# A change to a kernel

A Trainium2 kernel in raw Bass. Each change is traced through the code before it is run; then its result is given, and at the end why.

## The inputs

From the reference program:

~~~python
D_MODEL = 1024
BATCH = 1
SEQ = 1024
DEPTH = 1
GMLP_WIDTH = 512
GMLP_GROUPS = 8
GMLP_HEAD = GMLP_WIDTH // GMLP_GROUPS
CHUNK = 128
S5_WIDTH = 256
S5_GROUP_CH = 16
S5_GROUPS = S5_WIDTH // S5_GROUP_CH
S5_STATE = 64
P_TOTAL = 2 * GMLP_WIDTH + S5_WIDTH + 2 * D_MODEL
N_EXPERTS = 16
CAPACITY_FACTOR = 2
EXPERT_FF = 2048
EPS = 1e-6
HEAD_DIM = 128
HEADS_PER_GROUP = 4
DILATION_GROUPS = ((128, 1), (512, 4), (2048, 16))
N_GROUPS = 3
ATT_WIDTH = HEADS_PER_GROUP * HEAD_DIM
QKV_WIDTH = N_GROUPS * ATT_WIDTH
BAND_BLOCK = 128
LRU_WIDTH = D_MODEL
LRU_BLOCKS = 16
LRU_BLOCK_DIM = LRU_WIDTH // LRU_BLOCKS
CONV_WIDTH = 4
LRU_C = 8.0
N_BRANCHES = 2
NORM_EPS = 1e-6
NEG_INF = -1e30
SPLIT_SIZES = (QKV_WIDTH, QKV_WIDTH, QKV_WIDTH, ATT_WIDTH, LRU_WIDTH, LRU_WIDTH, N_BRANCHES * D_MODEL)
IN_WIDTH = 3 * QKV_WIDTH + ATT_WIDTH + 2 * LRU_WIDTH + N_BRANCHES * D_MODEL
_drawn_inputs = setup_inputs
def setup_inputs(seed=0):
    out = dict(first_inputs(seed))
    for name, value in second_inputs(seed + 1).items():
        if name != "x":
            out[name + "_2"] = value
    return out
def setup_inputs(seed=0):
    import zlib
    import numpy as np
    out = dict(_drawn_inputs(seed))
    spreads = {}
    factors = {'norm1_g': 3.227,
     'b_gate': 8.0,
     'gmlp_ln_g': 6.155,
     'gmlp_ln_b': 5.856,
     's5_lam_re': 200.0,
     's5_lam_im': 24.304,
     's5_log_dt': 79.424,
     's5_b_re': 149.784,
     's5_b_im': 140.304,
     's5_c_re': 172.504,
     's5_c_im': 107.4,
     's5_b_glu': 23.855,
     'norm2_g': 4.029,
     'final_g': 2.755,
     'b_mod_2': 4.299,
     'g_pre_2': 3.155,
     'conv_b_2': 6.723,
     'b_rg_2': 64.0,
     'b_ig_2': 64.0,
     'g_post_2': 11.455}
    for name, (base, spread) in spreads.items():
        noise = np.random.default_rng([zlib.crc32(name.encode()), seed]).standard_normal(out[name].shape)
        drawn = base * np.exp(spread * noise) if base else spread * noise
        out[name] = __import__('jax').numpy.asarray(drawn.astype(out[name].dtype))
    for name, factor in factors.items():
        out[name] = (out[name] * factor).astype(out[name].dtype)
    return out
~~~

## The kernel

This version passes the check below. Parts that the changes do not touch are left out, as marked.

~~~python
from contextlib import ExitStack
import numpy as np
import concourse.bass as bass
from concourse import mybir
F32 = mybir.dt.float32
F32R = mybir.dt.float32r
I32 = mybir.dt.int32
U32 = mybir.dt.uint32
ALU = mybir.AluOpType
ACT = mybir.ActivationFunctionType
AX = mybir.AxisListType
N_TOK = 1024
D = 1024
N_EXPERTS = 16
EPS = 1e-6
# ... lines 16 to 75 left out
    def then_inc(self, sem, by):
        return self
def counted(*args, **kwargs):
    return Counted()
class Engine:
    def __init__(self, signals, real):
        self.s, self.real, self.met, self.end = signals, real, {}, ("", 0)
    def wait_ge(self, sem, value):
        if self.met.get(sem, 0) < value:
            self.met[sem] = value
            if self.real is not None:
                self.real.wait_ge(self.s.handle(sem), value)
    def at(self, *key):
        if self.real is not None and key not in self.s.known:
            raise KeyError(key)
        return self.s.known.get(key, ("", 0))
    def inc(self, name, *key):
        sem = self.s.count(name, 1, (name, *key))
        self.end = self.s.known[(name, *key)]
        return sem, 1
    def dma(self, name, *key):
        sem = self.s.count(name, 16, (name, *key))
        name = self.s.known[(name, *key)][0]
        if name not in self.s.dmas:
            self.s.dmas.append(name)
        return sem, 16
    def mark(self, *key):
        self.s.known[key] = self.end
    def last(self):
        return self.end
    def step(self):
        return self.inc(self.STEP, self.s.values.get(self.STEP, 0))
    def evict(self, b, *key, of=None):
        name = f"bank{b}_free"
        fill = self.at(*of)[1] if of else self.met[f"bank{b}_full"]
        assert (name, fill) not in self.s.emptied, (name, fill, key)
        self.s.emptied.add((name, fill))
        self.s.count(name, 1, (name, self.s.values.get(name, 0)))
        self.end = (name, fill)
        if key:
            self.mark(*key)
        return self.s.handle(name), 1
class TensorEngine(Engine):
# ... lines 119 to 125 left out
    def fill(self, b, *key):
        self.s.fills[b] += 1
        name = f"bank{b}_full"
        self.s.count(name, 1, key)
        self.end = self.s.known[key]
        return self.s.handle(name), 1
# ... lines 132 to 165 left out
class Tiles:
# ... lines 167 to 170 left out
        self.bank = [ctx.enter_context(nc.psum_tensor(f"bank{i}", [128, 512], F32)) for i in range(8)]
# ... lines 172 to 176 left out
    def sb(self, name, word, shape, dt=F32):
        size = 1
# ... lines 179 to 200 left out
        self.r1 = sb("r1", const + 1968, [128, 8])
# ... lines 202 to 233 left out
    def first(self):
# ... lines 235 to 270 left out
        self.rows = self.dram("scr_rows", [1024, 1024])
# ... lines 272 to 296 left out
        self.last = (sb("e_last_h", z + 6144, [128, 1024], F32R), sb("e_last_l", z + 7168, [128, 1024], F32R))
# ... lines 298 to 344 left out
        self.o_w = (sb("o_wh", hid, [128, 8, 1024], F32R), sb("o_wl", hid + 8192, [128, 8, 1024], F32R))
        self.o_s = [(sb(f"o_h{i}", spl + 2048 * i, [128, 8, 128], F32R),
                     sb(f"o_l{i}", spl + 1024 + 2048 * i, [128, 8, 128], F32R)) for i in range(2)]
        self.o_raw = [sb(f"o_raw{i}", y + at, [128, 2048]) for i, at in enumerate((20440, 18392))] + self.b_raw
        self.o_junk = sb("o_junk", spl + 4096, [128, 1024])
        self.o_post = sb("o_post", spl + 5120, [128, 1024])
        self.o_x = [sb(f"o_x{i}", y + 16384 + 1024 * i, [128, 1024]) for i in range(2)]
        self.o_r = [sb(f"o_r{i}", y + 18432 + 1024 * i, [128, 1024]) for i in range(2)]
def shaped(a, k):
    return a.rearrange("p (k n) -> p k n", k=k)
def then(e):
    e.wait_ge(*e.last())
    return e
def three(e, out, a, b, first, last):
    e.matmul(out, a[0], b[0], start=first, stop=False)
    e.matmul(out, a[0], b[1], start=False, stop=False)
    return e.matmul(out, a[1], b[0], start=False, stop=last)
# ... lines 362 to 365 left out
def dve_rsqrt(e, ms, root, inv, tmp, out, ready):
    e.wait_ge(*e.at(*ready))
    e.reciprocal(inv, root).then_inc(*e.step())
    then(e).tensor_tensor(tmp, inv, inv, ALU.mult).then_inc(*e.step())
    then(e).scalar_tensor_tensor(tmp, tmp, -0.5, ms, ALU.mult, ALU.mult).then_inc(*e.step())
    then(e).scalar_tensor_tensor(out, tmp, 1.5, inv, ALU.add, ALU.mult).then_inc(*e.step())
# ... lines 372 to 383 left out
def w_tile(high, low, s, k, size=2048):
    return shaped(high[s][:, 0:size], k), shaped(low[s][:, 0:size], k)
def pe_channels(e, t, b, w, cols, hid, half, n_k, key, ready=None, behind=None):
    tok = slice(512 * half, 512 * half + 512)
    e.wait_ge(*e.free(b))
    for kk in range(n_k):
# ... lines 390 to 397 left out
    for kk in range(n_k):
# ... lines 399 to 403 left out
        for half in range(2):
# ... lines 405 to 445 left out
    e.activation(T(9), T(7), ACT.Sin, scale=0.5).then_inc(*e.step())
    e.activation(T(10), T(1), ACT.Tanh, scale=0.5).then_inc(*e.inc("s5_functions"))
# ... lines 448 to 563 left out
    e.activation(si, ph, ACT.Sin, scale=SIN_TURN).then_inc(*e.step())
    e.activation(ka, ph, ACT.Sin, scale=0.5 * SIN_TURN).then_inc(*e.inc("s5_table", b))
# ... lines 566 to 588 left out
def act_s5_turn(e, t, b):
    for d, bk in ((0, S5_BANKS[0]), (1, S5_BANKS[1])):
# ... lines 591 to 595 left out
        e.activation(t.win[:, d, :, 128:192], src[:, :, 0:64], ACT.Copy,
                     scale=-1.0).then_inc(*e.evict(bk, "s5_win", b, d))
# ... lines 598 to 704 left out
    for kk in range(4):
        turn(0, kk)
    for kk in range(8):
# ... lines 708 to 712 left out
    for kk in range(8):
# ... lines 714 to 719 left out
        ct, ab, half, b = slot // 4, slot // 2 % 2, slot % 2, slot // 8
# ... lines 721 to 751 left out
        for half in range(2):
# ... lines 753 to 790 left out
def act_first(e, t):
# ... lines 792 to 802 left out
    def square(i):
# ... lines 804 to 806 left out
        e.activation(t.a_junk[:, (0, 1, 0, 0, 1, 0)[i], :], t.a_x[:, i, :], ACT.Square,
                     accum_out=st[:, 0, i:i + 1]).then_inc(*e.inc("x_squared", i))
    def root(half):
        cols = slice(4 * half, 4 * half + 4)
# ... lines 811 to 813 left out
        at = slice(1024 * part, 1024 * part + 1024)
        e.wait_ge(*e.at(f"w1_part{part}_in"))
        e.activation(t.a_wh[0][:, at], t.a_raw[0][:, at], ACT.Copy).then_inc(*e.inc("w1_round", 0, part))
    def high(half, kk):
# ... lines 818 to 820 left out
        e.activation(t.a_hid[0][:, kk, 512 * half:512 * half + 512], t.bank[b][:, :], ACT.Identity,
                     scale=p["norm1_g"][:, kk:kk + 1]).then_inc(*e.inc("hid_high", half, kk))
# ... lines 823 to 828 left out
    def scale(i):
# ... lines 830 to 854 left out
    for kk in range(8):
# ... lines 856 to 862 left out
        ct, ab, half, b = slot // 4, slot // 2 % 2, slot % 2, slot // 8
# ... lines 864 to 884 left out
        for half in range(2):
# ... lines 886 to 904 left out
        for half in range(2):
# ... lines 906 to 923 left out
def dve_first(e, t):
# ... lines 925 to 937 left out
        cols = slice(4 * half, 4 * half + 4)
# ... lines 939 to 951 left out
        at = slice(1024 * part, 1024 * part + 1024)
# ... lines 953 to 956 left out
    def low(half, kk):
        b, at = 4 + kk % 4, slice(512 * half, 512 * half + 512)
        e.wait_ge(*e.at("pc_in"))
        e.wait_ge(*e.at("hid_high", half, kk))
        e.scalar_tensor_tensor(t.a_hid[1][:, kk, at], t.bank[b][:, :], p["norm1_g"][:, kk:kk + 1],
                               t.a_hid[0][:, kk, at].bitcast(F32), ALU.mult,
                               ALU.subtract).then_inc(*e.evict(b, "hid_made", half, kk, of=("x_turned", half, kk)))
# ... lines 964 to 1017 left out
    then(e).tensor_scalar(st[:, 2, :], mv[:, :, 1], EPS, None, ALU.add).then_inc(*e.inc("v_mean"))
# ... lines 1019 to 1036 left out
    def turn_br_a(kt):
        for half in range(2):
            b, tok = 4 + (2 * kt + half) % 4, slice(512 * half, 512 * half + 512)
            e.wait_ge(*e.at("ba_high", kt, half))
            e.tensor_tensor(t.ba[1][:, kt, tok], t.bank[b][:, :], t.ba[0][:, kt, tok].bitcast(F32),
                            ALU.subtract).then_inc(*e.evict(b, "ba_made", kt, half, of=("ba_turned", kt, half)))
# ... lines 1043 to 1059 left out
        for half in range(2):
            e.wait_ge(*e.at("glu_made", ct, half))
    e.tensor_tensor(t.y_s[:, :, :], t.y_s[:, :, :], t.y_g[:, :, :], ALU.mult).then_inc(*e.inc("y_gated"))
def sp_first(e, t):
# ... lines 1064 to 1083 left out
    for slot in range(32):
        ct, ab, half, n = slot // 4, slot // 2 % 2, slot % 2, slot % 4
# ... lines 1086 to 1090 left out
        e.dma_start(t.sig1[ct, half, ab], t.a_sig[n][:, :]).then_inc(*e.dma(f"sig_out{n}", "first", slot))
# ... lines 1092 to 1106 left out
def act_round_up(e, t, j):
# ... lines 1108 to 1113 left out
    e.activation(t.a_wh[s][:, 0:1536], t.a_raw[i % 2][:, 0:1536], ACT.Copy).then_inc(*e.inc("w2_round", i))
# ... lines 1115 to 1119 left out
def act_round_out(e, t, j):
# ... lines 1121 to 1123 left out
    e.activation(t.a_wo[0][:, :, 256 * j:256 * j + 256], shaped(t.a_raw[i % 2], 8),
                 ACT.Copy).then_inc(*e.inc("w2_round", i))
def dve_low_out(e, t, j):
    i, cols = W2_OUT[j], slice(256 * j, 256 * j + 256)
# ... lines 1128 to 1131 left out
def pe_out(e, t):
    banks = lambda n, b: 4 * (1 - b) + n % 4
    def branch(n, b):
        ct, half = n // 2, n % 2
        j, bk = ct // 2, banks(n, b)
        wt = w_tile(t.a_wh, t.a_wl, j % 2, 6, 1536)
        cols, tok = slice(128 * (ct % 2), 128 * (ct % 2) + 128), slice(512 * half, 512 * half + 512)
# ... lines 1139 to 1144 left out
        for kk in ks:
            rows = [a[:, kk, tok] for a in t.ba] if b else [a[:, kk - 4, tok] for a in t.bb_]
            m = three(e, t.bank[bk][:, :], [a[:, kk, cols] for a in wt], rows, kk == ks[0], kk == ks[-1])
        m.then_inc(*e.fill(bk, "branch", n, b))
# ... lines 1149 to 1156 left out
    def route(tt):
        s = tt % 2
        for j in range(2):
# ... lines 1160 to 1162 left out
            four_transposes(e, t, b, [t.xg[s][:, 512 * j + 128 * i:512 * j + 128 * i + 128] for i in range(4)]
                            ).then_inc(*e.fill(b, "xg_turned", tt, j))
    def logits(tt):
# ... lines 1166 to 1169 left out
        for kk in range(8):
# ... lines 1171 to 1173 left out
        m.then_inc(*(e.fill(7, "logits", tt) if tt == 7 else e.inc("logits", tt)))
    for tt in range(8):
        s = tt % 2
        for half in range(2):
# ... lines 1178 to 1185 left out
            m.then_inc(*e.fill(b, "out", tt, half))
# ... lines 1187 to 1196 left out
    m.then_inc(*e.fill(4, "scores_turned"))
    for half in range(2):
        e.wait_ge(*e.at("mod_made", 4 + half))
        e.wait_ge(*e.free(half))
        e.matmul(t.bank[half][:, :], t.k["ones"], t.acc[:, 2048 + 512 * half:2560 + 512 * half], start=True,
                 stop=True).then_inc(*e.fill(half, "post_summed", half))
# ... lines 1203 to 1207 left out
    m.then_inc(*e.fill(6, "mod_summed"))
# ... lines 1209 to 1212 left out
    m.then_inc(*e.fill(4, "best_turned"))
# ... lines 1214 to 1219 left out
def act_out(e, t):
    st = t.stat
    def split_merged(tt, k0=0, k1=8):
        if tt < 8:
            s = tt % 2
            merged_after(e, tt, k1)
            e.activation(t.mt[s][0][:, k0:k1, :], t.m_t[:, k0:k1, 128 * tt:128 * tt + 128],
                         ACT.Copy).then_inc(*e.inc("merged_high", tt, k0))
# ... lines 1228 to 1237 left out
    def route(tt):
        s = tt % 2
        for j in range(2):
# ... lines 1241 to 1246 left out
            e.activation(t.h2_t[s][:, 4 * j:4 * j + 4, :], t.bank[b][:, :].rearrange("p (k n) -> p k n", n=128),
                         ACT.Copy).then_inc(*e.evict(b, "h2_made", tt, j))
    for tt in range(8):
# ... lines 1250 to 1252 left out
        col = lambda i: st[:, i, tt:tt + 1]
        e.wait_ge(*e.at("x1_half", tt, 1))
        e.wait_ge(*e.at("branch", 15, 1))
        then(e).activation(t.sq[:, :], t.x_slot[tt % 2][:, :], ACT.Square,
                           accum_out=col(8)).then_inc(*e.inc("x1_squared", tt))
        e.wait_ge(*e.at("x1_mean", tt))
        e.activation(col(10), col(9), ACT.Sqrt).then_inc(*e.inc("x1_root", tt))
    route(7)
    for half in range(2):
        e.wait_ge(*e.at("post_summed", half))
        e.wait_ge(*e.at("merged_split", 7, 7))
        e.activation(t.mod_post[:, 512 * half:512 * half + 512], t.bank[half][:, :],
                     ACT.Copy).then_inc(*e.evict(half, "post_taken", half))
def dve_out(e, t):
# ... lines 1267 to 1277 left out
    for n in range(16):
        s = n % 2
        (ga, gb), (ba, bb) = t.a_gate[s], (n % 4, 4 + n % 4)
        for ab in range(2):
            e.wait_ge(*e.at(f"gate_in{s}{ab}", "first", n))
# ... lines 1283 to 1296 left out
        j, kk = 2 * (i // 16) + i % 2, i // 2 % 8
# ... lines 1298 to 1309 left out
    for tt in range(8):
# ... lines 1311 to 1315 left out
        for half in range(2):
# ... lines 1317 to 1330 left out
        col = lambda i: st[:, i, tt:tt + 1]
        e.wait_ge(*e.at("x1_squared", tt))
        e.tensor_scalar(col(9), col(8), 1.0 / D, EPS, ALU.mult, ALU.add).then_inc(*e.inc("x1_mean", tt))
# ... lines 1334 to 1337 left out
        then(e).tensor_scalar(t.xr[s][:, :], xg[:, :], col(13), None, ALU.mult).then_inc(*e.inc("row_made", tt))
    E, ki, sc, best, at, pick = t.r_tiles, t.r_ki, t.r_sc, t.r_best, t.r_at, t.r_pick
# ... lines 1340 to 1351 left out
    halves = lambda a: a.rearrange("p (h i n) -> p h i n", h=2, n=16)
    for half in range(2):
        then(e).tensor_tensor(E[:, 5, :].rearrange("p (i h n) -> p h i n", h=2, n=16)[:, half, :, :],
                              halves(E[:, 1, :])[:, half, :, :],
# ... lines 1356 to 1399 left out
def sp_out(e, t):
# ... lines 1401 to 1414 left out
    def load_gates(n):
        if n < 16:
# ... lines 1417 to 1421 left out
            for q in range(4):
                e.wait_ge(*e.at(f"sig_out{q}", "first", 28 + q))
            for ab in range(2):
                e.dma_start(t.a_gate[s][ab][:, :], t.sig1[n // 2, n % 2, ab]
                            ).then_inc(*e.dma(f"gate_in{s}{ab}", "first", n))
# ... lines 1427 to 1432 left out
    at = 4
# ... lines 1434 to 1462 left out
    for tt in range(8):
# ... lines 1464 to 1473 left out
        e.dma_start(t.rows[128 * tt:128 * tt + 128, :], t.xr[s][:, :]).then_inc(*e.dma(f"rows_out{s}", tt))
# ... lines 1475 to 1497 left out
def act_round_expert(e, t, i):
    if i < N_E_TILES:
# ... lines 1500 to 1502 left out
        e.activation(t.e_wh[s][:, 0:2048], t.e_raw[slot][:, 0:2048], ACT.Copy).then_inc(*e.inc("e_round", i))
# ... lines 1504 to 1510 left out
def pe_experts(e, t):
    def turn_rows(x):
        for j in range(2):
# ... lines 1514 to 1516 left out
            four_transposes(e, t, b, [t.e_rows[:, 512 * j + 128 * i:512 * j + 128 * i + 128] for i in range(4)]
                            ).then_inc(*e.fill(b, "rows_turned", x, j))
    def up_products(i, bank, x, kh, key):
# ... lines 1520 to 1525 left out
        for j in range(4):
            kk = 4 * kh + j
            m = three(e, t.bank[bank][:, :], [a[:, kk, :] for a in t.e_x], [a[:, j, :] for a in wt], kk == 0, kk == 7)
        m.then_inc(*(e.fill(bank, *key) if kh else e.inc("e_half", i)))
        e.mark("e_spent", i)
    def down_products(i, s, j):
# ... lines 1532 to 1538 left out
        for jj in range(2):
            kk = 2 * j + jj
            for n, (a, q) in enumerate(((t.hh, 0), (t.hh, 1), (t.hl, 0))):
                for half in range(2):
                    m = e.matmul(t.bank[4 + half][:, :], a[h][:, kk, :], wt[q][:, jj, 512 * half:512 * half + 512],
                                 start=(fq == 0 and kk == 0 and n == 0), stop=(fq == 3 and kk == 3 and n == 2))
                    if fq == 3 and kk == 3 and n == 2:
                        m.then_inc(*e.fill(4 + half, "down", s // 4, half))
# ... lines 1547 to 1549 left out
    def turn_hidden(s):
# ... lines 1551 to 1553 left out
        four_transposes(e, t, b, [t.e_hid[h][:, 128 * i:128 * i + 128] for i in range(4)]
                        ).then_inc(*e.fill(b, "hid_turned", s))
# ... lines 1556 to 1573 left out
def act_experts(e, t):
    def turn_rows(x):
        for j in range(2):
# ... lines 1577 to 1579 left out
            e.activation(t.e_x[0][:, 4 * j:4 * j + 4, :], t.bank[6 + j][:, :].rearrange("p (k n) -> p k n", n=128),
                         ACT.Copy).then_inc(*e.inc("e_x_high", x, j))
    def turn_hidden(s):
# ... lines 1583 to 1585 left out
        e.activation(t.hh[h][:, :, :], t.bank[b][:, :].rearrange("p (k n) -> p k n", n=128),
                     ACT.Copy).then_inc(*e.inc("hh_high", s))
# ... lines 1588 to 1590 left out
    for s in range(N_STEPS + 1):
# ... lines 1592 to 1609 left out
        if s:
# ... lines 1611 to 1615 left out
            if s == N_STEPS:
                for half in range(2):
                    e.wait_ge(*e.at("down", done, half))
                    e.activation(t.last[0][:, 512 * half:512 * half + 512], t.bank[4 + half][:, :], ACT.Identity,
                                 scale=t.gate[:, done:done + 1]).then_inc(*e.inc("last_high", half))
            elif (s - 1) % 4 == 3:
                for half in range(2):
# ... lines 1623 to 1625 left out
                    e.activation(t.e_y[:, 512 * half:512 * half + 512], t.bank[4 + half][:, :], ACT.Identity,
                                 scale=t.gate[:, done:done + 1]).then_inc(*e.evict(4 + half, "y_made", done, half))
def dve_experts(e, t):
    def turn_rows(x):
        for j in range(2):
            e.wait_ge(*e.at("e_x_high", x, j))
            e.tensor_tensor(t.e_x[1][:, 4 * j:4 * j + 4, :], t.bank[6 + j][:, :].rearrange("p (k n) -> p k n", n=128),
                            t.e_x[0][:, 4 * j:4 * j + 4, :].bitcast(F32),
                            ALU.subtract).then_inc(*e.evict(6 + j, "e_x", x, j, of=("rows_turned", x, j)))
    def turn_hidden(s):
        h, b = s % 2, 6 + s % 2
        e.wait_ge(*e.at("hh_high", s))
        e.tensor_tensor(t.hl[h][:, :, :], t.bank[b][:, :].rearrange("p (k n) -> p k n", n=128),
                        t.hh[h][:, :, :].bitcast(F32),
                        ALU.subtract).then_inc(*e.evict(b, "h_made", s, of=("hid_turned", s)))
    turn_rows(0)
    for s in range(N_STEPS + 1):
# ... lines 1643 to 1662 left out
        if s:
# ... lines 1664 to 1667 left out
            if s == N_STEPS:
                done = N_EXPERTS - 1
                for half in range(2):
                    cols = slice(512 * half, 512 * half + 512)
                    e.wait_ge(*e.at("last_high", half))
                    e.scalar_tensor_tensor(t.last[1][:, cols], t.bank[4 + half][:, :], t.gate[:, done:done + 1],
                                           t.last[0][:, cols].bitcast(F32), ALU.mult,
                                           ALU.subtract).then_inc(*e.evict(4 + half, "last_made", half,
                                                                      of=("down", done, half)))
def dve_last_rows(e, t):
    at = t.stat[:, 0:2, :]
# ... lines 1679 to 1687 left out
def pool_experts(e, t):
    def gather(x):
        if x < N_EXPERTS:
# ... lines 1691 to 1697 left out
            e.indirect_dma_start(t.e_rows[:, :], None, t.rows,
# ... lines 1699 to 1739 left out
def act_round_w(e, t, i):
# ... lines 1741 to 1750 left out
    e.activation(t.b_wh[s][:, 0:2048], t.b_raw[s][:, 0:2048], ACT.Copy).then_inc(*e.inc("w_round", i))
# ... lines 1752 to 1775 left out
def pe_turn_second(e, t, half, kk):
# ... lines 1777 to 1780 left out
    four_transposes(e, t, b, [t.b_s[4 * half + j][:, 128 * kk:128 * kk + 128] for j in range(4)]
                    ).then_inc(*e.fill(b, "b_turned", half, kk))
# ... lines 1783 to 1787 left out
def act_turn_second(e, t, half, behind):
    cols = slice(512 * half, 512 * half + 512)
    for kk in range(9):
        if kk < 8 and kk % 2 == 0:
# ... lines 1792 to 1794 left out
            e.activation(t.b_tmp[kk % 3][:, :], t.bank[b][:, :], ACT.Identity, scale=t.scale2[:, kk:kk + 1],
                         bias=t.shift2[:, kk:kk + 1]).then_inc(*e.evict(b, "b_shifted", half, kk))
        if kk > 0:
            e.wait_ge(*e.at("b_shifted", half, kk - 1))
            e.activation(t.b_hid[0][:, kk - 1, cols], t.b_tmp[(kk - 1) % 3][:, :],
                         ACT.Copy).then_inc(*e.inc("b_high", half, kk - 1))
        behind(kk)
def dve_turn_second(e, t, half, behind):
    cols = slice(512 * half, 512 * half + 512)
    for kk in range(10):
# ... lines 1805 to 1816 left out
def pe_place(e, t, i, part):
    e.wait_ge(*e.at("places_made"))
    for half in range(2):
        b, cols = PLACE_BANKS[i][half], slice(512 * half, 512 * half + 512)
# ... lines 1821 to 1825 left out
        m = e.matmul(t.bank[b][:, :], t.places[:, i, :], t.last[part][:, cols], start=part == 0, stop=part == 1)
        if part:
            m.then_inc(*e.fill(b, "placed", i, half))
def dve_add_placed(e, t, i):
    x = t.b_x1[i]
    for half in range(2):
        b, cols = PLACE_BANKS[i][half], slice(512 * half, 512 * half + 512)
# ... lines 1833 to 1843 left out
def act_square_rows(e, t, i, which):
# ... lines 1845 to 1853 left out
    e.activation(out[:, :], (t.b_x1, t.b_t)[which][i][:, :], ACT.Square,
                 accum_out=t.stat[:, which, i:i + 1]).then_inc(*e.inc("b_squared", i, which))
def act_scale_root(e, t, half):
    cols = slice(4 * half, 4 * half + 4)
    e.wait_ge(*e.at("b_mean", half))
    e.activation(t.stat[:, 4, cols], t.stat[:, 3, cols], ACT.Sqrt).then_inc(*e.inc("b_root", half))
def dve_scale(e, t, half):
    cols = slice(4 * half, 4 * half + 4)
    at = lambda n: t.stat[:, n, cols]
    e.wait_ge(*e.at("b_squared", 4 * half + 3, 0))
    e.wait_ge(*e.at("b_squared", 4 * half + 3, 1))
    e.tensor_scalar(at(2), at(0), 1.0 / D, EPS, ALU.mult, ALU.add).then_inc(*e.step())
    e.tensor_scalar(at(3), at(1), 1.0 / D, None, ALU.mult).then_inc(*e.step())
    then(e).scalar_tensor_tensor(at(3), at(2), EPS, at(3), ALU.mult, ALU.add).then_inc(*e.inc("b_mean", half))
    dve_rsqrt(e, *(at(n) for n in range(3, 8)), ("b_root", half))
# ... lines 1869 to 1873 left out
def act_scale(e, t, half):
    e.wait_ge(*e.at("b_rsqrt", half))
    for i in range(4 * half + 2, 4 * half + 4):
        e.activation(t.b_s[i][:, :], t.b_t[i][:, :], ACT.Copy, scale=t.stat[:, 7, i:i + 1]).then_inc(*e.step())
    e.mark("b_scaled_act", half)
def attention_units():
# ... lines 1880 to 1885 left out
        at = len(units)
# ... lines 1887 to 1895 left out
    return [(u, behind.get(i, [])) for i, u in enumerate(units)]
# ... lines 1897 to 1914 left out
def pe_second(e, t):
# ... lines 1916 to 1921 left out
    for kk in range(4):
        pe_turn_second(e, t, 0, kk)
    def first_head(half, behind):
# ... lines 1925 to 1928 left out
        for kk in range(8):
            e.wait_ge(*e.at("b_hid", half, kk))
            for which in range(2):
                m = three(e, t.bank[2 * which + half][:, :], [a[:, kk, 128 * which:128 * which + 128] for a in wt],
                          [a[:, kk, 512 * half:512 * half + 512] for a in t.b_hid], kk == 0, kk == 7)
                if kk == 7:
                    m.then_inc(*e.fill(2 * which + half, "qk", 0, which, half))
# ... lines 1936 to 1939 left out
        for i, at in ((5, 3), (6, 7), (7, 7)):
# ... lines 1941 to 1950 left out
    def scores(n):
# ... lines 1952 to 1954 left out
        for i in range(8):
            b, col, lo = 4 + i // 2, 256 * (i % 2), 0 if (i, 0) in blocks else 128
            ks = slice(128 * i - 128 + lo, 128 * i + 128)
            e.wait_ge(*e.at("qk_made", n, 1, 1))
            e.wait_ge(*e.free(b))
            m = three(e, t.bank[b][:, col + lo:col + 256], [x[:, 128 * i:128 * i + 128] for x in q],
                      [x[:, ks] for x in k], True, True)
            if i % 2:
                m.then_inc(*e.fill(b, "scores", n, i // 2))
    def turn(n, part):
        blocks = part_blocks(n, part)
        if blocks:
# ... lines 1967 to 1969 left out
            four_transposes(e, t, b, [t.t_s[:, q, 128 * j:128 * j + 128] for q, j in blocks]
                            ).then_inc(*e.fill(b, "p_turned", n, part))
    def turn_values(n):
        for j, b in enumerate(value_banks(n)[1]):
# ... lines 1974 to 1976 left out
            four_transposes(e, t, b, [t.t_vt[:, 128 * i:128 * i + 128] for i in range(4 * j, 4 * j + 4)]
                            ).then_inc(*e.fill(b, "v_turned", n, j))
    def read(n, half):
        blocks, k = blocks_of(n // 4), 2 * (n % 2)
        for q in range(4 * half, 4 * half + 4):
# ... lines 1982 to 1992 left out
            if q % 2:
                m.then_inc(*e.fill(b, "o_read", n, q // 2))
    for u, steps in attention_units():
        tile, first, last = unit_tile(u)
# ... lines 1997 to 2001 left out
        elif u[0] == "qk":
            n, half, which = u[1:]
            pe_channels(e, t, 2 * which + half, wt, slice(128 * which, 128 * which + 128), t.b_hid, half, 8,
                        ("qk", n, which, half), ("b_hid", half))
        elif u[0] == "values":
            n, half = u[1:]
            pe_channels(e, t, value_banks(n)[0][half], wt, slice(128 * (n % 2), 128 * (n % 2) + 128), t.b_hid, half, 8,
                        ("v", n, half), behind=behind_values if u == ("values", 1, 0) else None)
        else:
            j, half = u[1:]
            pe_channels(e, t, 2 * (j % 2) + half, wt, slice(128 * (j % 2), 128 * (j % 2) + 128), t.b_hid, half, 8,
                        ("ag", j, half))
        if last:
            e.mark("w_spent", tile)
        for step in steps:
# ... lines 2017 to 2025 left out
def act_second(e, t):
# ... lines 2027 to 2031 left out
        if kk in (5, 6):
# ... lines 2033 to 2038 left out
    def exps(n):
        blocks = blocks_of(n // 4)
        a, nm = t.t_a[2 * (n % 2):2 * (n % 2) + 2], t.t_nm[:, n % 2, :]
        for h in range(2):
            e.wait_ge(*e.at("maxima", n, h))
            for q in range(4 * h, 4 * h + 4):
                lo = 0 if (q, 0) in blocks else 128
                e.activation(t.t_s[:, q, lo:256], t.t_s[:, q, lo:256], ACT.Exp, scale=ATT_SCALE, bias=nm[:, q:q + 1],
                             accum_out=a[h][:, q % 4, 129:130]).then_inc(*e.step())
            e.mark("exps", n, h)
    def turn(n, part):
        blocks = part_blocks(n, part)
        if blocks:
# ... lines 2052 to 2054 left out
            e.activation(t.t_p[part][0][:, 0:len(blocks), :],
                         t.bank[4 + part][:, 0:128 * len(blocks)].rearrange("p (t n) -> p t n", n=128),
                         ACT.Copy).then_inc(*e.inc("p_high", n, part))
    def turn_values(n):
        for j, b in enumerate(value_banks(n)[1]):
# ... lines 2060 to 2062 left out
            e.activation(value_part(t, n, j, 0), t.bank[b][:, :].rearrange("p (t n) -> p t n", n=128),
                         ACT.Copy).then_inc(*e.inc("v_high", n, j))
    def read(n, half):
        k = 2 * (n % 2) + half
        for j in range(2):
# ... lines 2068 to 2071 left out
            e.activation(t.t_a[k][:, 2 * j:2 * j + 2, 0:128], read_bank(t, b)[:, :, 0, :],
                         ACT.Copy).then_inc(*e.step())
            e.mark("a_begun", n, 2 * half + j)
    def values(n, half):
# ... lines 2076 to 2079 left out
        e.activation(half_of(t.t_vt, r, half), t.bank[b][:, :].rearrange("p (l r) -> p r l", r=r),
                     ACT.Copy).then_inc(*e.evict(b, "vt_made", n, half))
    for u, steps in attention_units():
        tile, first, last = unit_tile(u)
# ... lines 2084 to 2095 left out
        if first and tile:
            act_round_w(e, t, tile + 1)
        if u[0] == "qk":
            n, half, which = u[1:]
            r = STRIDE[n // 4]
            size = 512 // r
# ... lines 2102 to 2104 left out
            e.activation(qk_part(t, n, which, half, 0), t.bank[2 * which + half][:, :].rearrange(
                "p (l r) -> p r l", r=r), ACT.Copy).then_inc(*e.inc("qk_high", n, which, half))
# ... lines 2107 to 2117 left out
        for step in steps:
# ... lines 2119 to 2130 left out
def half_of(tile, r, half):
    size = 512 // r
    return tile[:, :].rearrange("p (r l) -> p r l", r=r)[:, :, size * half:size * half + size]
# ... lines 2134 to 2139 left out
def dve_second(e, t):
# ... lines 2141 to 2155 left out
    def maxima(n):
# ... lines 2157 to 2159 left out
        for i in range(1, 8, 2):
# ... lines 2161 to 2166 left out
            for q in (i - 1, i):
                col, lo = 256 * (q % 2), 0 if (q, 0) in blocks else 128
                mask = t.k["pair"] if g == 2 else t.k["band"][:, lo:256]
                m = e.tensor_tensor_reduce(t.t_s[:, q, lo:256], t.bank[b][:, col + lo:col + 256], mask, 1.0, -3.0e38,
# ... lines 2171 to 2177 left out
    def turn(n, part):
        blocks = part_blocks(n, part)
        if blocks:
            high, low = (x[:, 0:len(blocks), :] for x in t.t_p[part])
            e.wait_ge(*e.at("p_high", n, part))
            e.tensor_tensor(low, t.bank[4 + part][:, 0:128 * len(blocks)].rearrange("p (t n) -> p t n", n=128),
                            high.bitcast(F32), ALU.subtract).then_inc(*e.evict(4 + part, "p_made", n, part,
                                                                             of=("p_turned", n, part)))
    def turn_values(n):
        for j, b in enumerate(value_banks(n)[1]):
            e.wait_ge(*e.at("v_high", n, j))
            e.tensor_tensor(value_part(t, n, j, 1), t.bank[b][:, :].rearrange("p (t n) -> p t n", n=128),
                            value_part(t, n, j, 0).bitcast(F32),
                            ALU.subtract).then_inc(*e.evict(b, "v_made", n, j, of=("v_turned", n, j)))
    def read(n, half):
        k = 2 * (n % 2) + half
        for j in range(2):
# ... lines 2195 to 2197 left out
            e.tensor_tensor(out, read_bank(t, b)[:, :, 1, :], out, ALU.add).then_inc(
                *e.evict(b, "a_made", n, 2 * half + j, of=("o_read", n, 2 * half + j)))
    for u, steps in attention_units():
        tile, first, last = unit_tile(u)
        if u == ("qk", 0, 0, 0):
            e.wait_ge(*e.at("b_t_out0", 3))
        if u == ("values", 0, 0):
# ... lines 2205 to 2213 left out
            dve_rsqrt(e, st[:, 2, :], st[:, 3, :], st[:, 4, :], st[:, 5, :], t.r1[:, :], ("r1_root",))
# ... lines 2215 to 2218 left out
        if first and tile:
            dve_low_w(e, t, tile + 1)
        if u[0] == "qk":
# ... lines 2222 to 2224 left out
            e.tensor_tensor(qk_part(t, n, which, half, 1), t.bank[b][:, :].rearrange("p (l r) -> p r l", r=r),
                            qk_part(t, n, which, half, 0).bitcast(F32),
                            ALU.subtract).then_inc(*e.evict(b, "qk_made", n, which, half, of=("qk", n, which, half)))
        for step in steps:
# ... lines 2229 to 2237 left out
def sp_second(e, t):
# ... lines 2239 to 2255 left out
    for u, steps in attention_units():
        tile, first, last = unit_tile(u)
        if u == ("qk", 0, 1, 0):
            sp_load_w(e, t, 2)
        if first and tile:
# ... lines 2261 to 2266 left out
        for step in steps:
# ... lines 2268 to 2288 left out
    for engine in ("pe", "act", "dve"):
# ... lines 2290 to 2295 left out
        for half in range(2):
# ... lines 2297 to 2302 left out
def pe_lru_gates(e, t, ct):
    for half in range(2):
        tok = slice(512 * half, 512 * half + 512)
# ... lines 2306 to 2308 left out
        for n, (w, x) in enumerate(((0, 0), (0, 1), (1, 0))):
            for k in range(2):
                b, rows = 4 + 2 * half + k, slice(64 * k, 64 * k + 64)
                m = e.matmul(t.bank[b][:, :], t.l_wgs[w][rows, :], t.l_cvs[x][rows, tok], start=n == 0, stop=n == 2)
                if n == 2:
                    m.then_inc(*e.fill(b, "lru_gate", ct, half, k))
def act_lru_gates(e, t, ct):
    rt, it, at, tt = t.l_t
    if ct:
        e.wait_ge(*e.at("lru_made", ct - 1))
    for half in range(2):
        for k in range(2):
            b, tok = 4 + 2 * half + k, slice(512 * half, 512 * half + 512)
            own, other = slice(64 * k, 64 * k + 64), slice(64 - 64 * k, 128 - 64 * k)
# ... lines 2323 to 2329 left out
    then(e).activation(at[:, :], rt[:, :], ACT.Exp, scale=t.decay[:, ct:ct + 1]).then_inc(*e.inc("lru_a", ct))
    e.wait_ge(*e.at("lru_a", ct))
    e.activation(rt[:, :], rt[:, :], ACT.Tanh, scale=t.decay[:, ct:ct + 1]).then_inc(*e.inc("lru_th", ct))
    e.activation(tt[:, :], at[:, :], ACT.Square).then_inc(*e.inc("lru_sq", ct))
    e.wait_ge(*e.at("lru_q", ct))
    e.activation(tt[:, :], tt[:, :], ACT.Sqrt, scale=-1.0, bias=t.k["tiny"]).then_inc(*e.inc("lru_root", ct))
def dve_lru_gates(e, t, ct):
    rt, it, at, tt = t.l_t
# ... lines 2338 to 2350 left out
def pe_lru(e, t):
    for ct in range(8):
# ... lines 2353 to 2355 left out
        for which in range(2):
            for half in range(2):
                pe_channels(e, t, 2 * which + half, wt, slice(128 * which, 128 * which + 128), t.b_hid, half, 8,
# ... lines 2359 to 2364 left out
    for slot in range(32):
        ct, which, half, b = slot // 4, slot // 2 % 2, slot % 2, slot % 4
        tile = 28 + ct
        e.wait_ge(*e.at("w_split", tile))
        pe_channels(e, t, b, w_tile(t.b_wh, t.b_wl, tile % 2, 8), slice(128 * which, 128 * which + 128), t.b_hid,
# ... lines 2370 to 2374 left out
        if slot in turns:
# ... lines 2376 to 2379 left out
            four_transposes(e, t, b, [t.mix[:, j, :] for j in range(4)]).then_inc(*e.fill(b, "mix_turned", i))
def act_lru(e, t):
    p = t.p
    for ct in range(8):
        tile, s = 20 + ct, ct % 2
        act_round_w(e, t, tile + 1)
        for which in range(2):
            for half in range(2):
# ... lines 2388 to 2390 left out
                if which == 0:
                    if ct >= 2:
                        e.wait_ge(*e.at("conv_made", ct - 2))
                    e.activation(t.l_u[s][:, 3 + 512 * half:515 + 512 * half], t.bank[b][:, :],
                                 ACT.Copy).then_inc(*e.evict(b, "u_made", ct, half))
# ... lines 2396 to 2400 left out
                if which == 0 and half == 1:
                    if ct >= 2:
                        e.wait_ge(*e.at("lru_iu", ct - 2))
                    then(e).activation(t.l_cv[s][:, :], t.l_u[s][:, 3:1027], ACT.Identity,
                                       scale=p["conv_w"][:, ct:ct + 1],
# ... lines 2406 to 2412 left out
        e.activation(t.l_cvs[0][:, :], t.l_cv[s][:, :], ACT.Copy).then_inc(*e.inc("cv_high", ct))
        e.wait_ge(*e.at(f"l_wg_in{s}", ct))
        e.activation(t.l_wgs[0][:, :], t.l_wg[s][:, :], ACT.Copy).then_inc(*e.inc("wg_high", ct))
    mixes, turns = mix_slots()
    for slot in range(32):
# ... lines 2418 to 2426 left out
        if slot in turns:
            i = turns[slot]
            e.wait_ge(*e.at("gated2", i))
            e.activation(t.m_ba[0][:, :, 128 * i:128 * i + 128], t.g_in[i % 2][:, :, :],
                         ACT.Copy).then_inc(*e.inc("m_ba_high", i))
        if slot in mixes:
            i = mixes[slot]
            e.wait_ge(*e.at("mix_top", i))
            e.activation(t.sm[:, 1, :, :], t.sm[:, 1, :, :], ACT.Exp, scale=ATT_SCALE).then_inc(*e.inc("mix_exp", i))
        if slot == 30:
            act_round_pab(e, t, 0)
def dve_lru(e, t):
# ... lines 2439 to 2455 left out
    for slot in range(32):
# ... lines 2457 to 2460 left out
        if slot in turns:
            i = turns[slot]
            b, tok, g = 4 + i % 4, slice(128 * i, 128 * i + 128), t.g_in[i % 2]
# ... lines 2464 to 2509 left out
def sp_lru(e, t):
# ... lines 2511 to 2517 left out
    def load_heads(i):
        if i < 8:
            rows = slice(128 * i, 128 * i + 128)
# ... lines 2521 to 2523 left out
            e.dma_start(t.a_in[:, :, :], t.scr_heads[rows]).then_inc(*e.dma("a_in", i))
            if i >= 2:
                e.wait_ge(*e.at("m_ba", i - 2))
            e.dma_start(t.g_in[i % 2][:, :, :], t.scr_g[:, :, rows].rearrange("k p n -> p k n")
# ... lines 2528 to 2535 left out
        ct, which, half, n = slot // 4, slot // 2 % 2, slot % 2, slot % 4
# ... lines 2537 to 2553 left out
def act_round_pab(e, t, i):
# ... lines 2555 to 2557 left out
    e.activation(t.b_wh[s][:, 0:1536], t.b_raw[s][:, 0:1536], ACT.Copy).then_inc(*e.inc("pab_round", i))
# ... lines 2559 to 2565 left out
        e.wait_ge(*e.at("m_ba", 7))
    else:
        e.wait_ge(*e.at("pab_split", 4 + j))
    e.dma_start(t.o_raw[j][:, :], t.ins["w_o"][j]).then_inc(*e.dma(f"raw{j}_in", "wo", j))
def act_round_wo(e, t, j, free):
    e.wait_ge(*e.at(f"raw{j}_in", "wo", j))
    e.wait_ge(*e.at(*free))
    e.activation(t.o_w[0][:, :, 256 * j:256 * j + 256], shaped(t.o_raw[j], 8),
                 ACT.Copy).then_inc(*e.inc("wo_round", j))
def dve_low_wo(e, t, j):
    cols = slice(256 * j, 256 * j + 256)
    e.wait_ge(*e.at("wo_round", j))
    e.tensor_tensor(t.o_w[1][:, :, cols], shaped(t.o_raw[j], 8), t.o_w[0][:, :, cols].bitcast(F32),
                    ALU.subtract).then_inc(*e.inc("wo_split", j))
def out_parts(i):
    size = 256 if i == 0 else 512
    return size, [(2 * (i % 2) + j * size // 512, size * j) for j in range(1024 // size)]
def pe_up(e, t):
    def branch(n, which):
        half, bk, tile = n % 2, 4 * which + n % 4, n // 2
        wt = w_tile(t.b_wh, t.b_wl, tile % 2, 12, 1536)
        rows = t.p_l if which else t.m_ba
        tok, size = slice(512 * half, 512 * half + 512), 8 if which else 4
        e.wait_ge(*e.at("pab_split", tile))
        e.wait_ge(*e.free(bk))
        e.wait_ge(*e.at("m_ba", 7))
        for kk in range(size):
            if which:
                e.wait_ge(*e.at("p_l", kk))
            m = three(e, t.bank[bk][:, :], [a[:, 4 * which + kk, :] for a in wt], [a[:, kk, tok] for a in rows],
                      kk == 0, kk == size - 1)
        m.then_inc(*e.fill(bk, "up2", n, which))
    for n in range(4):
        branch(n, 0)
    for n in range(16):
        if n >= 4:
            branch(n, 0)
        branch(n, 1)
        if n % 2:
            e.mark("pab_spent", n // 2)
    for i in range(8):
        s = i % 2
        size, parts = out_parts(i)
        for b, at in parts:
            e.wait_ge(*e.at("o_split", i))
            e.wait_ge(*e.free(b))
            e.wait_ge(*e.at("wo_split", min(3, (at + size - 1) // 256)))
            for kk in range(8):
                m = three(e, t.bank[b][:, at % 512:at % 512 + size], [a[:, kk, :] for a in t.o_s[s]],
                          [a[:, kk, at:at + size] for a in t.o_w], kk == 0, kk == 7)
            if (at + size) % 512 == 0:
                m.then_inc(*e.fill(b, "out2", i, at // 512))
def act_up(e, t):
    for kk in range(8):
        e.wait_ge(*e.at("merge", 31))
        e.wait_ge(*e.at("lru_made", 7))
        e.activation(t.p_l[0][:, kk, :], t.lru[:, kk, :], ACT.Copy).then_inc(*e.inc("p_lh", kk))
        if kk == 1:
            act_round_pab(e, t, 1)
    def split_out(i):
        if i < 8:
            e.wait_ge(*e.at("o_made", 14 + i // 4))
            if i >= 2:
                e.wait_ge(*e.at("out2", i - 2, 1))
            e.activation(t.o_s[i % 2][0][:, :, :], t.p_o[:, :, 128 * i:128 * i + 128],
                         ACT.Copy).then_inc(*e.inc("o_high", i))
    for n in range(16):
        if n % 2 and n // 2 + 2 < 8:
            act_round_pab(e, t, n // 2 + 2)
        if n == 14:
            split_out(0)
            act_round_wo(e, t, 0, ("up2", 14, 1))
            act_round_wo(e, t, 1, ("up2", 14, 1))
    for j in (2, 3):
        act_round_wo(e, t, j, ("up2", 15, 1))
    st = t.stat
    for i in range(8):
        split_out(i + 1)
        col = lambda n: st[:, n, i:i + 1]
        for half in range(2):
            e.wait_ge(*e.at("out2", i, half))
            e.wait_ge(*e.at("o_made", 14))
# ... lines 2648 to 2653 stand in the diff
    for kk in range(8):
        e.wait_ge(*e.at("p_lh", kk))
        e.tensor_tensor(t.p_l[1][:, kk, :], t.lru[:, kk, :], t.p_l[0][:, kk, :].bitcast(F32),
                        ALU.subtract).then_inc(*e.inc("p_l", kk))
        if kk == 1:
            dve_low_pab(e, t, 1)
    def split_out(i):
        if i < 8:
            e.wait_ge(*e.at("o_high", i))
            e.wait_ge(*e.at("o_made", 14 + i // 4))
            high, low = t.o_s[i % 2]
# ... lines 2665 to 2677 left out
                              ALU.add).then_inc(*e.inc("o_made", n))
        if n % 2 and ct + 2 < 8:
            dve_low_pab(e, t, ct + 2)
        if n == 14:
            split_out(0)
            dve_low_wo(e, t, 0)
            dve_low_wo(e, t, 1)
    for j in (2, 3):
        dve_low_wo(e, t, j)
    st = t.stat
    for i in range(8):
# ... lines 2689 to 2708 stand in the diff
        if n < 16:
            s = n % 2
            e.wait_ge(*e.at("merge", 31))
            if n < 2:
                e.wait_ge(*e.at("w_spent", 34 + s))
            else:
                e.wait_ge(*e.at("o_made", n - 2))
            for q in range(4):
                e.wait_ge(*e.at(f"m_sig_out{q}", 28 + q))
            for ab in range(2):
                e.dma_start(t.p_gate[s][ab][:, :], t.sig2[n // 2, n % 2, ab]
# ... lines 2720 to 2725 left out
        if n % 2 and n // 2 + 4 < 8:
            sp_load_pab(e, t, n // 2 + 4)
        if n == 11:
            for j in range(4):
                sp_load_wo(e, t, j)
    def load_x(i):
        if i < 8:
            s = i % 2
            e.wait_ge(*e.at("up2", 15, 1))
            e.wait_ge(*e.at("o_made", 15))
# ... lines 2736 to 2742 stand in the diff
    e.wait_ge(*e.at("post_out"))
# ... lines 2744 to 2751 stand in the diff
def tensor_program(e, t):
    pe_first(e, t)
    pe_out(e, t)
    pe_experts(e, t)
    pe_second(e, t)
    pe_lru(e, t)
    pe_up(e, t)
def scalar_program(e, t):
    act_first(e, t)
    act_out(e, t)
# ... lines 2762 to 2788 left out
        for engine, run in ((TensorEngine, tensor_program), (ScalarEngine, scalar_program),
                            (VectorEngine, vector_program), (PoolEngine, pool_program),
                            (SyncEngine, sync_program)):
# ... lines 2792 to 2826 left out
def _tiles(w, cols, n_k):
    w = np.asarray(w).reshape(n_k, 128, -1)
    out = np.empty((len(cols), 128, n_k, len(cols[0])), np.float32)
    for i, cc in enumerate(cols):
# ... lines 2831 to 2852 left out
    cols = [ar(1024, 1280)]
# ... lines 2854 to 2881 left out
    cols = []
# ... lines 2883 to 2899 left out
def kernel(**inputs):
# ... lines 2901 to 2907 left out
    out = nc.dram_tensor("out_0_dram", (1, N_TOK, D), F32, kind="ExternalOutput").ap()
# ... lines 2909 to 2911 left out
~~~

## The check

Each version is built for the chip and then run in the instruction-level simulator with its race detector on. The run must end, and the outputs must be finite and agree with the reference within bounds. A version can fail by a data race, a semaphore race, a deadlock, NaN or inf, wrong values, a read of memory that it has not written, or a refusal by the build. The simulator fills memory that was never written with NaN and refuses most reads of bytes that still belong to an earlier tile. The race detector takes semaphore waits and drains, with what follows from them, as order. Queue order serves between TensorE's matmuls and transposes, except in the row-tile case below; on another engine it does not order a compute instruction's write after an earlier compute instruction's read, whatever the distance. It also counts as data races, when nothing orders them, two engines on one PSUM bank and 32-partition quadrant, reads included; two matmuls from different row tiles of one tiling mode into one bank and quadrant; and two Pool instructions in which different Q7 cores both read or both write the same 16 partitions, the cores being counted from each operand's start partition. A wait on an engine's compute instruction covers its earlier compute instructions. Most reads of SBUF or PSUM bytes last written under another tensor's name are refused, padding included.

## Change 1, to the kernel above

~~~diff
--- before.py
+++ after.py
@@ -2648,6 +2648,10 @@
             e.wait_ge(*e.at("o_made", 15))
             then(e).activation(t.o_junk[:, 512 * half:512 * half + 512], t.bank[2 * (i % 2) + half][:, :], ACT.Square,
                                accum_out=col(half)).then_inc(*e.inc("o_squared", i, half))
+            if half == 0:
+                e.wait_ge(*e.at(f"o_x_in{i % 2}", i))
+                e.activation(t.o_x[i % 2][:, :], t.o_x[i % 2][:, :], ACT.Copy,
+                             scale=t.r1[:, i:i + 1]).then_inc(*e.inc("o_x_scaled", i))
         e.wait_ge(*e.at("o_mean", i))
         e.activation(col(4), col(3), ACT.Sqrt).then_inc(*e.inc("o_root", i))
 def dve_up(e, t):
@@ -2689,20 +2693,23 @@
         split_out(i + 1)
         s = i % 2
         col = lambda n: st[:, n, i:i + 1]
+        halves = [slice(512 * half, 512 * half + 512) for half in range(2)]
+        e.wait_ge(*e.at("post_in"))
+        if i >= 2:
+            e.wait_ge(*e.at(f"out_stored{s}", i - 2))
+        for half, cols in enumerate(halves):
+            e.wait_ge(*e.at("out2", i, half))
+            e.tensor_tensor(t.o_r[s][:, cols], t.bank[2 * s + half][:, :], t.o_post[:, cols],
+                            ALU.mult).then_inc(*e.step())
+        e.wait_ge(*e.at("o_squared", i, 0))
         e.wait_ge(*e.at("o_squared", i, 1))
         e.tensor_tensor(col(2), col(0), col(1), ALU.add).then_inc(*e.step())
         then(e).tensor_scalar(col(3), col(2), 1.0 / D, EPS, ALU.mult, ALU.add).then_inc(*e.inc("o_mean", i))
         dve_rsqrt(e, *(col(n) for n in range(3, 8)), ("o_root", i))
-        then(e).wait_ge(*e.at("post_in"))
-        if i >= 2:
-            e.wait_ge(*e.at(f"out_stored{s}", i - 2))
-        for half in range(2):
-            cols = slice(512 * half, 512 * half + 512)
-            e.scalar_tensor_tensor(t.o_r[s][:, cols], t.bank[2 * s + half][:, :], col(7), t.o_post[:, cols], ALU.mult,
-                                   ALU.mult).then_inc(*e.evict(2 * s + half, of=("out2", i, half)))
-        e.wait_ge(*e.at(f"o_x_in{s}", i))
-        then(e).scalar_tensor_tensor(t.o_r[s][:, :], t.o_x[s][:, :], t.r1[:, i:i + 1], t.o_r[s][:, :], ALU.mult,
-                                     ALU.add).then_inc(*e.inc("result", i))
+        then(e).wait_ge(*e.at("o_x_scaled", i))
+        for half, cols in enumerate(halves):
+            e.scalar_tensor_tensor(t.o_r[s][:, cols], t.o_r[s][:, cols], col(7), t.o_x[s][:, cols], ALU.mult,
+                                   ALU.add).then_inc(*e.evict(2 * s + half, "result", i, half, of=("out2", i, half)))
 def sp_up(e, t):
     ins = t.ins
     def load_gates(n):
@@ -2736,7 +2743,8 @@
             e.wait_ge(*e.at("b_t_out0", 3))
             e.wait_ge(*e.at("b_t_out1", 7))
             if i >= 2:
-                e.wait_ge(*e.at("result", i - 2))
+                for half in range(2):
+                    e.wait_ge(*e.at("result", i - 2, half))
             e.dma_start(t.o_x[s][:, :], t.scr_t[128 * i:128 * i + 128, :]).then_inc(*e.dma(f"o_x_in{s}", i))
     load_x(0)
     load_x(1)
@@ -2744,8 +2752,13 @@
     e.dma_start(t.o_post[:, :], t.scr_post).then_inc(*e.dma("post_in"))
     for i in range(8):
         s = i % 2
-        e.wait_ge(*e.at("result", i))
-        e.dma_start(t.out[0, 128 * i:128 * i + 128, :], t.o_r[s][:, :]).then_inc(*e.dma(f"out_stored{s}", i))
+        rows = slice(128 * i, 128 * i + 128)
+        e.wait_ge(*e.at("result", i, 0))
+        if i == 7:
+            e.dma_start(t.out[0, rows, 0:512], t.o_r[s][:, 0:512]).then_inc(*e.dma("out_begun"))
+        e.wait_ge(*e.at("result", i, 1))
+        cols = slice(512 if i == 7 else 0, 1024)
+        e.dma_start(t.out[0, rows, cols], t.o_r[s][:, cols]).then_inc(*e.dma(f"out_stored{s}", i))
         load_x(i + 2)
     for name in list(e.s.dmas):
         e.wait_ge(name, e.s.values[name])
~~~

### Trace

1. The hunks.
- Hunk 1, `act_up`: after the half-0 Square, a wait on `o_x_in{i % 2}` and an in-place Copy of `t.o_x[i % 2]` scaled by `t.r1[:, i:i + 1]`, counting the new `o_x_scaled`.
- Hunk 2, `dve_up`: the read of `t.bank[2 * s + half]` moves from after `dve_rsqrt` to the top of the trip, as `tensor_tensor` with `t.o_post` into `t.o_r[s]`, behind `post_in`, `out_stored{s}` and `out2`. A wait on `o_squared, i, 0` is added. The final op becomes two half-wide ops on `o_r`, `col(7)` and `o_x`, which carry the `evict` and mark `"result", i, half`.
- Hunk 3, `load_x`: waits on both halves of `result, i - 2`.
- Hunk 4, `sp_up`: waits on both halves of `result`; for i = 7 the store splits into columns 0:512 (new `out_begun`) and 512:1024.

2. Who fills the banks. In `pe_up`, `out_parts(0)` has size 256 and gives (bank, at) = (0, 0), (0, 256), (1, 512), (1, 768). The fill fires when `(at + size) % 512 == 0`, so `out2, 0, 0` is bank 0 and `out2, 0, 1` is bank 1. For i = 1 the parts are (2, 0), (3, 512); for i = 4 banks 0 and 1; for i = 7 banks 2 and 3. Each bank is `[128, 512]` F32, written on all four quadrants.

3. ScalarE's reads. For each half it waits on `out2, i, half`, `o_made, 14`, `o_made, 15` and its own last instruction, then runs `activation(t.o_junk[...], t.bank[2 * (i % 2) + half][:, :], ACT.Square, ...)` and counts `o_squared, i, half`. This reads the whole bank on 128 partitions.

4. VectorE's reads before the change. The bank reads stood after `e.wait_ge(*e.at("o_squared", i, 1))`. A wait on the half-1 Square covers the earlier half-0 Square, so both ScalarE reads had ended before VectorE touched either bank.

5. VectorE's reads after the change. `e.tensor_tensor(t.o_r[s][:, cols], t.bank[2 * s + half][:, :], t.o_post[:, cols], ALU.mult)` now comes before both `o_squared` waits. Is VectorE's read ordered after ScalarE's Square of the same bank? The waits in front of it at i = 0 are these:
- `split_out(1)` waits on `o_high, 1`. ScalarE counts that in its own `split_out(i + 1)`, at the top of trip 0, before the Squares of trip 0. It covers only earlier ScalarE instructions.
- `o_made, 14 + i // 4` is VectorE's own count.
- `post_in` is a DMA issued behind `post_out`, ahead of the store loop, with no wait on `o_squared`.
- `out2, 0, half` comes from TensorE, the same event that releases ScalarE.
None of them follows `o_squared, 0, 0`. Lines 2665 to 2677, the tail of `split_out` and the start of the `n` loop, are left out; any wait there must be met before TensorE can fill `out2` of the next tile, and the printed waits name no Square.

6. Is the order the other way round? Before the half-0 Square of trip 0, ScalarE waits on `o_made, 14` and `o_made, 15`, both counted in VectorE's n loop before the tile loop. Its `split_out(1)` waits on `o_made, 14` only. The moved `tensor_tensor` counts only `e.step()`, and ScalarE waits on neither of its two counts. The first later VectorE event that ScalarE awaits is `o_mean, 0`, after both Squares. So nothing puts the Square behind VectorE's read.

7. Later trips. At i = 4 VectorE waits on `out_stored0, 2`, `o_high, 5` and `out2, 4, half`. ScalarE's `split_out(5)` again precedes the Squares of trip 4, and the store of tile 2 follows only trip 2. At i = 7 `split_out(8)` is empty, and both engines read banks 2 and 3 once `out2, 7, half` arrives. The Trainium skill, "PSUM — Partial Sum Buffer", states that two engines on one bank and quadrant collide, reads against reads included, and that the guard is by bank, not by address. The check counts the same pair as a data race. Bank 0 at i = 0 is the first unordered pair, and it repeats on every trip.

8. Bank release. The `evict` now rides on an op that does not read the bank. It follows the `o_squared` waits and VectorE's earlier bank reads, which a wait on the later instruction covers. Each bank still gets one `evict` per fill with `of=("out2", i, half)`, so the assert holds and TensorE's `e.free(b)` for tile i + 2 is met as before.

9. The in-place Copy on `o_x`. It waits on `o_x_in{s}, i`, so the load has landed. VectorE reads `o_x[s]` after `wait_ge(*e.at("o_x_scaled", i))`. The load of tile i + 2 waits on `result, i`, both halves, which follows that read and through it the Copy. ScalarE's neighbours write `o_junk` and `stat`, not `o_x`. The half-1 Square's `then(e)` now waits on `o_x_scaled`, which only delays it.

10. `t.r1` gains ScalarE as reader. It is written by `dve_rsqrt` in `dve_second`; ScalarE's wait on `o_made, 15`, a later VectorE instruction, covers that write. A `[128, 1]` scale on `ACT.Copy` is an SBUF operand of the form `act_scale` uses.

11. `o_r`. The first write waits on `out_stored{s}, i - 2`, which followed `result, i - 2`. The final op reads `o_r` after `then(e)` waits on the last `dve_rsqrt` step, a later VectorE instruction than the `tensor_tensor` pair. `o_raw[1]` starts at y + 18392 and overlaps `o_r[0]` at y + 18432 and the tail of `o_x[1]`. Its ScalarE and VectorE readers lie behind `wo_split`, which TensorE awaits before `out2, 0, 0`, so the earlier write into `o_r[0]` follows them.

12. `result` keys. `evict` marks `"result", i, half` as (`bank{b}_free`, fill number), one per bank, and SP waits on both. At i = 7, `out_begun` covers columns 0:512 and `out_stored1` columns 512:1024: disjoint, and the semaphores of both are in `e.s.dmas` for the closing waits.

13. Deadlock. ScalarE at trip i needs `o_x_in, i`, which needs the store loop to pass `result, i - 2`; that needs `o_x_scaled, i - 2`, an earlier trip. At i = 0 and 1 the loads are issued up front. No cycle forms.

14. Values. Before: `o_x * r1 + bank * rs * post`. After: `(bank * post) * rs + (o_x * r1)`. These agree up to rounding.

15. Weighing. Steps 8 to 14 close on printed waits. Steps 5 to 7 leave ScalarE's Square and VectorE's moved `tensor_tensor` reading one PSUM bank on all quadrants with no semaphore between them in either direction. The missing order holds on every schedule and is met first at tile 0, bank 0. The run is expected to fail there with a data race, a PSUM bank conflict.

Verdict before the run: it fails with a data race (chance of passing: 3 in 100).

### Result

The version failed with a data race.

~~~text
PsumBankConflict: PSUM bank conflict (core 0): DVE READ(bank0) and the earlier Activation READ(bank0) both use PSUM bank 0, partitions 0-31, and nothing orders them: the earlier instruction is Activation instruction #1369 and engine DVE is only synchronized with Activation instructions through #1368.
Prior Instruction I-18142 : ACT Activation wait:S[high]>=291 out=[dt.float32@o_junk_295_set:[[1024, 128], [1, 512]], dt.float32@stat_51_set:[[128, 128], [1, 1]]] in=[dt.float32@bank0_set:[[512, 128], [1, 512]], 0, 1, 0] func=ActivationFunctionType.Square  update:S[squared]++1
Current Instruction I-22217 : DVE TensorTensor wait:S[bank0_full]>=104 out=[dt.float32@o_r0_299_set:[[1024, 128], [1, 512]]] in=[dt.float32@bank0_set:[[512, 128], [1, 512]], dt.float32@o_post_296_set:[[1024, 128], [1, 512]]] op=AluOpType.mult  update:S[dve_step]++1
~~~

## Trying a fix

Step 5 found this, with steps 6 and 7: I-22217 is the moved `tensor_tensor` on bank0, and I-18142, Activation #1369, the half-0 Square; DVE is synchronized only through #1368. Each half's bank read needs its own `o_squared` wait in front, on every trip.

~~~diff
--- before.py
+++ after.py
@@ -2700,8 +2700,7 @@
         for half, cols in enumerate(halves):
             e.wait_ge(*e.at("out2", i, half))
+            e.wait_ge(*e.at("o_squared", i, half))
             e.tensor_tensor(t.o_r[s][:, cols], t.bank[2 * s + half][:, :], t.o_post[:, cols],
                             ALU.mult).then_inc(*e.step())
-        e.wait_ge(*e.at("o_squared", i, 0))
-        e.wait_ge(*e.at("o_squared", i, 1))
         e.tensor_tensor(col(2), col(0), col(1), ALU.add).then_inc(*e.step())
         then(e).tensor_scalar(col(3), col(2), 1.0 / D, EPS, ALU.mult, ALU.add).then_inc(*e.inc("o_mean", i))
~~~

Each VectorE bank read now follows the Square of that bank, while the half-1 Square uses another bank. The wait closes no cycle: the Squares need `out2` and earlier counts, and the Copy between them needs only `o_x_in`, which hangs on tile i - 2. The statistics still follow both Squares, since the loop waits for both. No count or space changes. The remaining risk is a second fault in the unexecuted part: the `result` keys, the Copy or the split store. Chance of passing: 91 in 100.

The patched version passed the check.

The pass confirms that the conflict is gone and that no second fault shows in the simulator; on a chip the patched version was not run. The patch cures the fault and gives up the overlap of the two reads of one bank. The half-1 read now also waits behind the Copy, which comes before the half-1 Square on ScalarE. The half-0 read may still run beside the half-1 Square. Two corrections: "which hangs on tile i - 2" fails for tiles 0 and 1, since `load_x` waits on `result` only under `if i >= 2`. "Each half's bank read needs its own `o_squared` wait" is too strict: one wait on `o_squared, i, 1` ahead of both reads, as in the kernel before the change, would order them too.

## Why change 1 failed

The deciding rule is in the Trainium skill, "PSUM — Partial Sum Buffer": two engines on one bank and 32-partition quadrant collide, reads against reads included. Before the change, `e.wait_ge(*e.at("o_squared", i, 1))` stood ahead of VectorE's bank reads and covered both Squares. A chip would be harmed where the two reads overlap: that page reports a `PSUM_COLLISION` error and mostly wrong data for colliding readers.

The trace in hindsight. Steps 5 and 6 decided it, and step 7 named the bank. The message prints `o_r0`, which fits tile 0, and no tile number.

Step 5 rested partly on the left-out tail of `split_out`; the message shows that no covering wait stands there. The write of `r1` in step 10 is printed, in `dve_second`'s `dve_rsqrt` call, which passes `t.r1[:, :]` as `out`, and in the last line of `dve_rsqrt`.

The patched version keeps the `evict` on the final ops, the in-place Copy, the `result` marks per half and the split store, and it passed. That supports steps 8 to 13 past the conflict, though no run tested those hunks one by one. No second fault was named.

To carry over. When a VectorE read of a PSUM bank is moved earlier to overlap work, check that waits still order it, one way or the other, against every access of the same bank and quadrant by another engine, reads included. A shared wait on the TensorE fill does not order the two readers against each other.
